# PEER feed-forward on the Vector engine: gate normalisation, expert ranking and their milestones interleaved with the shallow gather loop

A Trainium2 kernel in raw Bass, reviewed for correctness before it was run.

## The reference

~~~python
import jax, jax.numpy as jnp
from jax import lax
import numpy as np
D_MODEL = 2048
BATCH = 1
SEQ = 512
DEPTH = 1
DEC_BATCH = 1
DEC_SEQ = 32
PAST_LEN = 128
CHUNK = 64
Q_BLOCK = 128
EPS = 1e-6
NEG_INF = -1e30
N_MOD = 6
MLA_HEADS = 8
QK_NOPE = 128
QK_ROPE = 64
V_HEAD = 128
KV_LORA = 512
ROPE_THETA = 10000.0
FOX_HEADS = 8
FOX_HEAD_DIM = 128
FORGET_BIAS_INIT = 2.0
PEER_HEADS = 8
N_KEYS = 128
N_EXPERTS = N_KEYS * N_KEYS
PEER_QDIM = 256
PEER_TOPK = 16
PEER_BLOCK = 128
MLA_Q_COLS = MLA_HEADS * (QK_NOPE + QK_ROPE)
FOX_COLS = FOX_HEADS * FOX_HEAD_DIM
SPLIT_0 = MLA_Q_COLS
SPLIT_1 = SPLIT_0 + KV_LORA
SPLIT_2 = SPLIT_1 + QK_ROPE
SPLIT_3 = SPLIT_2 + 3 * FOX_COLS
SPLIT_4 = SPLIT_3 + FOX_HEADS
SPLIT_5 = SPLIT_4 + D_MODEL
IN_COLS = SPLIT_5 + D_MODEL
kernel_name = "mla_fox_peer_streaming_encoder_step"
def rms_norm(x, g):
    x32 = x.astype(jnp.float32)
    y = x32 * lax.rsqrt(jnp.mean(x32 * x32, axis=-1, keepdims=True) + EPS)
    return (y * g.astype(jnp.float32)).astype(x.dtype)
def modulate(x, g, shift, scale):
    return rms_norm(x, g) * (1 + scale[:, None, :]) + shift[:, None, :]
def rope(x, pos):
    half = QK_ROPE // 2
    inv = 1.0 / (ROPE_THETA ** (jnp.arange(0, QK_ROPE, 2, dtype=jnp.float32) / QK_ROPE))
    ang = pos.astype(jnp.float32)[:, None] * inv[None, :]
    cos = jnp.cos(ang)[None, :, None, :]
    sin = jnp.sin(ang)[None, :, None, :]
    x32 = x.astype(jnp.float32)
    x1, x2 = x32[..., :half], x32[..., half:]
    return jnp.concatenate([x1 * cos - x2 * sin, x1 * sin + x2 * cos], axis=-1).astype(x.dtype)
def block_attention(q, k, v, q_pos, k_pos, chunk_causal, f_q=None, f_k=None):
    b, sq, h, dk = q.shape
    scale = dk ** -0.5
    def attend(args):
        qb, pb, fb = args
        s = jnp.einsum('bqhd,bkhd->bhqk', qb, k).astype(jnp.float32) * scale
        if f_k is not None:
            s = s + (jnp.swapaxes(fb, 1, 2)[..., :, None] - jnp.swapaxes(f_k, 1, 2)[..., None, :])
        if chunk_causal:
            ok = (pb[:, None] // CHUNK) >= (k_pos[None, :] // CHUNK)
        else:
            ok = pb[:, None] >= k_pos[None, :]
        s = jnp.where(ok, s, NEG_INF)
        p = jax.nn.softmax(s, axis=-1).astype(v.dtype)
        return jnp.einsum('bhqk,bkhd->bqhd', p, v)
    if sq > Q_BLOCK and sq % Q_BLOCK == 0:
        nb = sq // Q_BLOCK
        to_blocks = lambda a: jnp.moveaxis(a.reshape((b, nb, Q_BLOCK) + a.shape[2:]), 1, 0)
        fb = None if f_q is None else to_blocks(f_q)
        out = lax.map(attend, (to_blocks(q), q_pos.reshape(nb, Q_BLOCK), fb))
        return jnp.moveaxis(out, 0, 1).reshape(b, sq, h, -1)
    return attend((q, q_pos, f_q))
def mla_mixer(q_cols, ckv, kr, pos, cache_lat, cache_kr, kv_norm_g, w_ukv):
    b, s, _ = q_cols.shape
    q = q_cols.reshape(b, s, MLA_HEADS, QK_NOPE + QK_ROPE)
    q = jnp.concatenate([q[..., :QK_NOPE], rope(q[..., QK_NOPE:], pos)], axis=-1)
    lat = rms_norm(ckv, kv_norm_g)
    k_r = rope(kr[:, :, None, :], pos)[:, :, 0, :]
    lat_all = jnp.concatenate([cache_lat, lat], axis=1)
    kr_all = jnp.concatenate([cache_kr, k_r], axis=1)
    n_keys = lat_all.shape[1]
    kv = jnp.einsum('blc,ce->ble', lat_all, w_ukv).reshape(b, n_keys, MLA_HEADS, QK_NOPE + V_HEAD)
    k_nope, v = kv[..., :QK_NOPE], kv[..., QK_NOPE:]
    k = jnp.concatenate([k_nope, jnp.broadcast_to(kr_all[:, :, None, :], (b, n_keys, MLA_HEADS, QK_ROPE))], axis=-1)
    k_pos = jnp.arange(n_keys, dtype=jnp.int32)
    o = block_attention(q, k, v, pos, k_pos, True)
    return o.reshape(b, s, MLA_HEADS * V_HEAD), lat, k_r
def fox_mixer(qkv, f_logit, f_bias, pos, cache_k, cache_v, cache_logf):
    b, s, _ = qkv.shape
    past = cache_k.shape[1]
    qkv = qkv.reshape(b, s, 3, FOX_HEADS, FOX_HEAD_DIM)
    q, k, v = qkv[:, :, 0], qkv[:, :, 1], qkv[:, :, 2]
    logf = jax.nn.log_sigmoid(f_logit.astype(jnp.float32) + f_bias.astype(jnp.float32))
    k_all = jnp.concatenate([cache_k, k], axis=1)
    v_all = jnp.concatenate([cache_v, v], axis=1)
    f_all = jnp.cumsum(jnp.concatenate([cache_logf.astype(jnp.float32), logf], axis=1), axis=1)
    k_pos = jnp.arange(past + s, dtype=jnp.int32)
    o = block_attention(q, k_all, v_all, pos, k_pos, False, f_all[:, past:], f_all)
    return o.reshape(b, s, FOX_COLS), k, v, logf
def peer_ffn(h, w_q, keys1, keys2, u_tab, v_tab):
    b, s, d = h.shape
    t = b * s
    hf = h.reshape(t, d)
    q = (hf @ w_q).reshape(t, PEER_HEADS, PEER_QDIM).astype(jnp.float32)
    half = PEER_QDIM // 2
    s1 = jnp.einsum('thd,nd->thn', q[..., :half], keys1.astype(jnp.float32))
    s2 = jnp.einsum('thd,nd->thn', q[..., half:], keys2.astype(jnp.float32))
    v1, i1 = lax.top_k(s1, PEER_TOPK)
    v2, i2 = lax.top_k(s2, PEER_TOPK)
    cand = (v1[..., :, None] + v2[..., None, :]).reshape(t, PEER_HEADS, PEER_TOPK * PEER_TOPK)
    cidx = (i1[..., :, None] * N_KEYS + i2[..., None, :]).reshape(t, PEER_HEADS, PEER_TOPK * PEER_TOPK)
    sc, sel = lax.top_k(cand, PEER_TOPK)
    expert = jnp.take_along_axis(cidx, sel, axis=-1)
    gate = jax.nn.softmax(sc, axis=-1)
    pad = (-t) % PEER_BLOCK
    nb = (t + pad) // PEER_BLOCK
    hb = jnp.pad(hf, ((0, pad), (0, 0))).reshape(nb, PEER_BLOCK, d)
    eb = jnp.pad(expert, ((0, pad), (0, 0), (0, 0))).reshape(nb, PEER_BLOCK, PEER_HEADS, PEER_TOPK)
    gb = jnp.pad(gate, ((0, pad), (0, 0), (0, 0))).reshape(nb, PEER_BLOCK, PEER_HEADS, PEER_TOPK)
    def expert_block(args):
        hx, ex, gx = args
        a = jnp.einsum('td,thkd->thk', hx, u_tab[ex]).astype(jnp.float32)
        w = (gx * jax.nn.gelu(a, approximate=False)).astype(hx.dtype)
        return jnp.einsum('thk,thkd->td', w, v_tab[ex])
    out = lax.map(expert_block, (hb, eb, gb)).reshape(nb * PEER_BLOCK, d)[:t]
    return out.reshape(b, s, d)
def trunk_layer(x, c, cache_lat, cache_kr, cache_k, cache_v, cache_logf,
                w_ada, b_ada, norm1_g, w_in, fox_fbias, kv_norm_g, w_ukv, w_o_mla, w_o_fox,
                w_out, norm2_g, peer_wq, peer_keys1, peer_keys2, peer_u, peer_v):
    b, s, _ = x.shape
    past = cache_lat.shape[1]
    pos = past + jnp.arange(s, dtype=jnp.int32)
    mod = jax.nn.silu(c) @ w_ada + b_ada
    shift1, scale1, gate1, shift2, scale2, gate2 = jnp.split(mod, N_MOD, axis=-1)
    h = modulate(x, norm1_g, shift1, scale1)
    proj = h @ w_in
    q_mla, ckv, kr, qkv_fox, f_logit, g_mla, g_fox = jnp.split(
        proj, [SPLIT_0, SPLIT_1, SPLIT_2, SPLIT_3, SPLIT_4, SPLIT_5], axis=-1)
    o_mla, lat_new, kr_new = mla_mixer(q_mla, ckv, kr, pos, cache_lat, cache_kr, kv_norm_g, w_ukv)
    o_fox, k_new, v_new, logf_new = fox_mixer(qkv_fox, f_logit, fox_fbias, pos, cache_k, cache_v, cache_logf)
    merged = jax.nn.sigmoid(g_mla) * (o_mla @ w_o_mla) + jax.nn.sigmoid(g_fox) * (o_fox @ w_o_fox)
    x = x + gate1[:, None, :] * (merged @ w_out)
    h2 = modulate(x, norm2_g, shift2, scale2)
    x = x + gate2[:, None, :] * peer_ffn(h2, peer_wq, peer_keys1, peer_keys2, peer_u, peer_v)
    return x, (lat_new, kr_new, k_new, v_new, logf_new)
def setup_inputs(seed: int = 0) -> dict:
    key = jax.random.key(seed)
    ks = jax.random.split(key, 32)
    nrm = lambda k, shape, sc: jax.random.normal(k, shape, jnp.float32) * sc
    d = D_MODEL
    return {
        'x_prompt': nrm(ks[0], (BATCH, SEQ, d), 1.0),
        'x_sample': nrm(ks[1], (DEC_BATCH, DEC_SEQ, d), 1.0),
        'c_prompt': nrm(ks[2], (BATCH, d), 1.0),
        'c_sample': nrm(ks[3], (DEC_BATCH, d), 1.0),
        'cache_mla_latent': nrm(ks[4], (DEPTH, DEC_BATCH, PAST_LEN, KV_LORA), 1.0),
        'cache_mla_krope': nrm(ks[5], (DEPTH, DEC_BATCH, PAST_LEN, QK_ROPE), 1.0),
        'cache_fox_k': nrm(ks[6], (DEPTH, DEC_BATCH, PAST_LEN, FOX_HEADS, FOX_HEAD_DIM), 1.0),
        'cache_fox_v': nrm(ks[7], (DEPTH, DEC_BATCH, PAST_LEN, FOX_HEADS, FOX_HEAD_DIM), 1.0),
        'cache_fox_logf': jax.nn.log_sigmoid(nrm(ks[8], (DEPTH, DEC_BATCH, PAST_LEN, FOX_HEADS), 1.0) + FORGET_BIAS_INIT),
        'w_ada': nrm(ks[9], (DEPTH, d, N_MOD * d), 0.5 * d ** -0.5),
        'b_ada': nrm(ks[10], (DEPTH, N_MOD * d), 0.02),
        'norm1_g': 1.0 + nrm(ks[11], (DEPTH, d), 0.02),
        'w_in': nrm(ks[12], (DEPTH, d, IN_COLS), d ** -0.5),
        'fox_fbias': FORGET_BIAS_INIT + nrm(ks[13], (DEPTH, FOX_HEADS), 0.5),
        'kv_norm_g': 1.0 + nrm(ks[14], (DEPTH, KV_LORA), 0.02),
        'w_ukv': nrm(ks[15], (DEPTH, KV_LORA, MLA_HEADS * (QK_NOPE + V_HEAD)), KV_LORA ** -0.5),
        'w_o_mla': nrm(ks[16], (DEPTH, MLA_HEADS * V_HEAD, d), (MLA_HEADS * V_HEAD) ** -0.5),
        'w_o_fox': nrm(ks[17], (DEPTH, FOX_COLS, d), FOX_COLS ** -0.5),
        'w_out': nrm(ks[18], (DEPTH, d, d), d ** -0.5),
        'norm2_g': 1.0 + nrm(ks[19], (DEPTH, d), 0.02),
        'peer_wq': nrm(ks[20], (DEPTH, d, PEER_HEADS * PEER_QDIM), d ** -0.5),
        'peer_keys1': nrm(ks[21], (DEPTH, N_KEYS, PEER_QDIM // 2), (PEER_QDIM // 2) ** -0.5),
        'peer_keys2': nrm(ks[22], (DEPTH, N_KEYS, PEER_QDIM // 2), (PEER_QDIM // 2) ** -0.5),
        'peer_u': nrm(ks[23], (DEPTH, N_EXPERTS, d), d ** -0.5),
        'peer_v': nrm(ks[24], (DEPTH, N_EXPERTS, d), 1.0),
        'final_g': 1.0 + nrm(ks[25], (d,), 0.02),
    }
def reference(x_prompt, x_sample, c_prompt, c_sample, cache_mla_latent, cache_mla_krope,
              cache_fox_k, cache_fox_v, cache_fox_logf, w_ada, b_ada, norm1_g, w_in, fox_fbias,
              kv_norm_g, w_ukv, w_o_mla, w_o_fox, w_out, norm2_g, peer_wq, peer_keys1, peer_keys2,
              peer_u, peer_v, final_g):
    xp, xs = x_prompt, x_sample
    bp = xp.shape[0]
    states_p, states_s = [], []
    for l in range(DEPTH):
        w = (w_ada[l], b_ada[l], norm1_g[l], w_in[l], fox_fbias[l], kv_norm_g[l], w_ukv[l],
             w_o_mla[l], w_o_fox[l], w_out[l], norm2_g[l], peer_wq[l], peer_keys1[l],
             peer_keys2[l], peer_u[l], peer_v[l])
        xp, st_p = trunk_layer(xp, c_prompt,
                               jnp.zeros((bp, 0, KV_LORA), xp.dtype),
                               jnp.zeros((bp, 0, QK_ROPE), xp.dtype),
                               jnp.zeros((bp, 0, FOX_HEADS, FOX_HEAD_DIM), xp.dtype),
                               jnp.zeros((bp, 0, FOX_HEADS, FOX_HEAD_DIM), xp.dtype),
                               jnp.zeros((bp, 0, FOX_HEADS), jnp.float32), *w)
        xs, st_s = trunk_layer(xs, c_sample, cache_mla_latent[l], cache_mla_krope[l],
                               cache_fox_k[l], cache_fox_v[l], cache_fox_logf[l], *w)
        states_p.append(st_p)
        states_s.append(st_s)
    sp = [jnp.stack([st[i] for st in states_p]) for i in range(5)]
    ss = [jnp.stack([st[i] for st in states_s]) for i in range(5)]
    y_prompt = rms_norm(xp, final_g)
    y_sample = rms_norm(xs, final_g)
    return (y_prompt, y_sample, sp[0], sp[1], sp[2], sp[3], sp[4], ss[0], ss[1], ss[2], ss[3], ss[4])
_drawn_inputs = setup_inputs
def setup_inputs(seed=0):
    import zlib
    import numpy as np
    out = dict(_drawn_inputs(seed))
    spreads = {}
    factors = {'cache_mla_krope': 2.912,
     'cache_fox_logf': 20.399,
     'norm1_g': 2.987,
     'kv_norm_g': 2.995,
     'final_g': 7.396,
     'norm2_g': 2.872}
    for name, (base, spread) in spreads.items():
        noise = np.random.default_rng([zlib.crc32(name.encode()), seed]).standard_normal(out[name].shape)
        drawn = base * np.exp(spread * noise) if base else spread * noise
        out[name] = __import__('jax').numpy.asarray(drawn.astype(out[name].dtype))
    for name, factor in factors.items():
        out[name] = (out[name] * factor).astype(out[name].dtype)
    return out
~~~

## The kernel before

This version passed the check below.

Parts that the change does not touch are left out, as marked.

~~~python
import numpy as np
import concourse.bass as bass
from concourse import mybir
from contextlib import ExitStack
D, TP, TS, PAST = 2048, 512, 32, 128
T = TP + TS
P = 128
KC = D // P
NH, HD, ROPE, LORA = 8, 128, 64, 512
NKEY = T + PAST
QT = TP // P
NT = QT + 1
WG = (2 * P, 2 * P + TS)
CG = (0, 2 * P, T)
KHALF = NKEY // 2
CHUNK = 64
EPS = 1e-6
NEG = -1e30
SC_MLA = float(HD + ROPE) ** -0.5
SC_FOX = float(HD) ** -0.5
PH, NK, TOPK = 8, 128, 16
SLOTS = PH * TOPK
RING = 4
FB = 8
GR = 4
LAPS = 3
HB = 6
N_MOD = 6 * KC
ADA_A = 2 * KC
CKV, KRF, FOXV, MLAV = 4, 1, 8, 2
B_CKV = ADA_A
B_KRF = B_CKV + CKV
B_MLAV = B_KRF + KRF
B_MLA = B_MLAV + MLAV
B_FOXV = B_MLA + 4 * NH
B_FOX = B_FOXV + FOXV
B_MERGE = B_FOX + 4 * NH
B_OUT = B_MERGE + 4 * KC
B_WQ = B_OUT + 2 * KC
B_UT = B_WQ + KC
DN = 2
TD = DN * P
TURN = 37
NB = B_UT + NK * NK // P
GT = ((0, 1), (2, 3, 4))
KT = ((0, 1), (0, 1, 2, 3, 4, 5))
SEQ, AT, UNIT = list(range(ADA_A)), {}, {}
def place(g, kind, j, b):
    AT[g, kind, j] = len(SEQ)
    SEQ.append(b)
def unit(*key):
    UNIT[key] = len(UNIT)
# ... lines 53 to 102 left out
S_UT = len(SEQ)
MG = KC * WG[1] + 4 * WG[1]
SC_AT = (((2, 0), (2, 128)), ((2, 0), (3, 0), (4, 0)))
SC_W = ((128, 256), (384, 512, TS + PAST))
PR_AT = ((0, 128), (0, 384, 896))
PR_W = 384 + 512 + TS + PAST
# ... lines 109 to 122 left out
def build(nc, wstream, x_t, c_t, c_rows, b_ada, g1, g2, kvg, final_g, fbias, lat_cache, kr_cache, kf_cache, vf_cache,
          logf_cache, keys, peer_u, peer_v, aug_ones, consts, outs):
    F32, U32 = mybir.dt.float32, mybir.dt.uint32
    ACT, ALU, AX = mybir.ActivationFunctionType, mybir.AluOpType, mybir.AxisListType
    (y_p, y_s, lat_p, kr_p, kf_p, vf_p, lf_p, lat_s, kr_s, kf_s, vf_s, lf_s) = outs
    clay, cw = const_layout()
    aug_q_dram = nc.dram_tensor("aug_q", (NH, 2, T), F32).ap()
    kT_dram = nc.dram_tensor("kT_dram", (NH, P, WG[0]), F32).ap()
    x2_dram = nc.dram_tensor("x2_dram", (2, P, D), F32).ap()
    dots_dram = nc.dram_tensor("dots_dram", (NK * NK, TD), F32).ap()
    aug_k_dram = nc.dram_tensor("aug_k", (NH, 2, NKEY), F32).ap()
    with ExitStack() as ctx:
        def sb(name, shape, dt=F32):
            return ctx.enter_context(nc.sbuf_tensor(name, shape, dt))
        def sem(name):
            return ctx.enter_context(nc.semaphore(name))
# ... lines 139 to 168 left out
        F_W = WG[1] + PAST
# ... lines 170 to 173 left out
        crow = late[:, 0:2 * D].rearrange("p (g n) -> p g n", g=2)
        h2_acc = [late[:, t * D:(t + 1) * D] for t in range(2)]
        g2b = late[:, 2 * D:3 * D]
        fgb = sb("fgb", [P, D])
# ... lines 178 to 189 left out
        NC = TOPK * TOPK
        class Routing:
            def __init__(self, nt, width):
                at = [0]
                def route(w, pat, dt=None, **kw):
                    x = arena[:, at[0]:at[0] + w]
                    at[0] += w
                    assert at[0] <= offs["latT"]
                    return (x if dt is None else x.bitcast(dt)).rearrange(pat, **kw)
                nl = 2 * nt
                self.q = route(2 * width, "p (b t) -> p b t", b=2)
# ... lines 201 to 242 left out
        SL = NT * SLOTS
# ... lines 244 to 248 left out
        quads = [ctx.enter_context(nc.psum_tensor(f"pq{i}", [P, D], F32)) for i in range(2)]
# ... lines 250 to 292 left out
        ss_free = [sem(f"ss_free{j}") for j in range(LAPS)]
        sort_ok, last_ps, last_ok, need_ok = sem("sort_ok"), sem("last_ps"), sem("last_ok"), sem("need_ok")
        dots_seen = sem("dots_seen")
        zero_ok, zero_out = sem("zero_ok"), sem("zero_out")
        s_clear = sem("s_clear")
        tok_ps, tok_ok, x2_out = sem("tok_ps"), sem("tok_ok"), sem("x2_out")
        dot_ok, gelu_ok = sem("dot_ok"), sem("gelu_ok")
        acc_ok, sum_ps = sem("acc_ok"), sem("sum_ps")
        y_pre, y_ss, y_rs, y_ok, y_rs2 = sem("y_pre"), sem("y_ss"), sem("y_rs"), sem("y_ok"), sem("y_rs2")
        y_out = sem("y_out")
        block = ctx.enter_context(nc.Block())
        NSMALL = 7
        A_PARTS = ((0, ADA_A // 4 - 2), (ADA_A // 4 - 2, ADA_A // 4))
        def later(i):
            return not isinstance(i, int) or i > 0
        def unit_done(key):
            return UNIT[key] + 1
        def unit_bank(key):
            return UNIT[key] % 2
        def unit_free(key):
            return UNIT[key] // 2
        NU = len(UNIT)
        QS, TRIPS = TS * SLOTS // P, NK // 4
        S_COL = QT * SLOTS
        T_H2S, T_FIN0, T_GELU_S, T_RANKED, T_LAST = 8, 13, 22, 11, 18
        BATCHES = [(r, t) for t in (2, 3) for r in range(TOPK)]
        ORDER = ([("u", 0, c) for c in range(SLOTS)] + [("u", 1, c) for c in range(SLOTS)]
                 + [("v", 0, c) for c in range(SLOTS)] + [("x", 0, 0)]
                 + [("v", 1, c) for c in range(SLOTS // 2)] + [("u", QT, c) for c in range(QS)]
                 + [("v", 1, c) for c in range(SLOTS // 2, SLOTS)] + [("x", 1, 0)]
                 + [("v", QT, c) for c in range(QS)]
                 + [("v", t, FB * r + e) for r, t in BATCHES for e in range(FB)])
        TAIL = len(ORDER) - DN * SLOTS
        N_LAST, N_NEED = TAIL - 98, TAIL - 45
        uses = [0] * (GR + RING)
        N_WIDE = TAIL + 5 * FB
        ENTRY = []
        for n, (kind, t, c) in enumerate(ORDER):
            slot = n % GR if n < N_WIDE else (n - N_WIDE) % (GR + RING)
            ENTRY.append((kind, t, c, slot, uses[slot]))
            uses[slot] += 1
        @block.sync
        def _(sp):
            for n, b in enumerate(SEQ):
                sp.wait_ge(w_used[n % RING], n // RING + 1)
                sp.dma_start(ring[:, n % RING, :], wstream[b]).then_inc(w_in[n % RING], 16)
            with sp.Fori(0, TRIPS) as i:
                for j in range(4):
                    n = S_UT + j
                    sp.wait_ge(w_used[n % RING], i + (n // RING + 1))
                    sp.dma_start(ring[:, n % RING, :], wstream[i * 4 + (B_UT + j)]).then_inc(w_in[n % RING], 16)
        @block.tensor
        def _(pe):
            def mm(out, lhsT, rhs, start=True, stop=True):
                return nc.tensor.matmul(out, lhsT, rhs, start=start, stop=stop)
            def tr(out, in_):
                p = in_.shape[0]
                return nc.tensor.transpose(out, in_, ident[0:p, 0:p])
# ... lines 351 to 372 left out
            for t0, t1 in A_PARTS:
                with pe.Fori(t0, t1) as i:
                    for j in range(4):
                        ada_row(0, j, i, pb[2 + j][0:2, 0:P])
# ... lines 377 to 480 left out
            def scores_fox(g, h):
# ... lines 482 to 491 left out
                for i, t in enumerate(GT[g]):
# ... lines 493 to 496 left out
                    else:
                        parts = [(0, CG[1], kA[:, h % 2, :], 0)] if g == 1 else []
                        parts.append((own, (t + 1) * P, kn[:, 0:(t + 1) * P - own], own))
                    for c0, c1, keys_of, at in parts:
                        mm(ps[:, c0:c1], qn[:, q], keys_of, True, False)
# ... lines 502 to 660 left out
            def dense(t0, t1):
                with pe.Fori(t0, t1) as i:
                    for j in range(4):
                        n = S_UT + j
# ... lines 665 to 700 left out
        def _(act):
# ... lines 702 to 711 left out
            AFFINE = (((0, slice(0, WG[0]), 0),), ((1, slice(0, 2 * P), 0), (1, slice(2 * P, WG[1]), 1)))
            def norm(n, scale0, parts, coef):
                with act.Fori(0, KC) as k:
                    act.wait_ge(hn_ok, n * KC + k + 1)
                    act.wait_ge(cf_ok, coef)
# ... lines 717 to 741 left out
            root(0, 0, T)
            with act.Fori(*A_PARTS[1]) as i:
                rows_trip(i)
            norm(0, 0, AFFINE[0] + AFFINE[1], 1)
# ... lines 746 to 989 left out
            def keep_x2(t):
                act.wait_ge(tok_ps, t + 1)
                to_sbuf(h2_acc[t])
                act.wait_ge(tok_ok, t + 1)
                act.dma_start(x2_dram[t], h2_acc[t]).then_inc(x2_out, 16)
            def keep_g2():
                act.wait_ge(tok_ps, 3)
                to_sbuf(g2b)
            def keep_h2(t):
                act.wait_ge(tok_ps, t + 4)
                act.wait_ge(x2_out, 32)
                to_sbuf(h2_acc[t])
            mixers(0)
            merge(0)
            act.dma_start(fgb[:, :], final_g.to_broadcast([P, D])).then_inc(fg_in, 16)
            root(1, CG[0], CG[1])
            norm(1, 3 * KC, AFFINE[0], 2)
            queries(0, {3: lambda: keep_x2(0), 6: lambda: keep_x2(1), 9: keep_g2, 12: lambda: keep_h2(0)})
            keep_h2(1)
            act.wait_ge(smx_in, 1)
            ga = gates[:, 0:2 * SLOTS]
            a(ga, ga, ACT.Exp).then_inc(smx_ok, 1)
            mixers(1)
            merge(1)
            root(2, CG[1], CG[2])
            norm(2, 3 * KC, AFFINE[1], 2)
            act.wait_ge(s_clear, 1)
            queries(1, {})
            def dense_out(i, first=False):
                for j in range(4):
                    act.wait_ge(a_ps, 4 * i + j + 1)
                    if not first or j >= 2:
                        act.wait_ge(a_st[j % 2], 32 * i + 16 * (j // 2))
                    a(stage[:, j % 2, :], pb[j % 2][:, 0:TD], ACT.Gelu).then_inc(a_free[j % 2], 1)
                    act.wait_ge(a_free[j % 2], 2 * i + j // 2 + 2)
                    act.dma_start(dots_dram[bass.ds(P * (4 * i + j), P), :], stage[:, j % 2, :]).then_inc(a_st[j % 2], 16)
            act.wait_ge(zero_out, 16 * NH)
            gelu(1, SLOTS, SLOTS)
            dense_out(0, True)
            with act.Fori(1, 3) as i:
                dense_out(i)
            act.wait_ge(smx_in, 2)
            gb = gates[:, 2 * SLOTS:SL]
            a(gb, gb, ACT.Exp).then_inc(smx_ok, 1)
            with act.Fori(3, T_H2S) as i:
                dense_out(i)
            act.wait_ge(tok_ps, 6)
            act.wait_ge(rt_used, 2 * PH)
            act.wait_ge(route_ok, 2)
            to_sbuf(h2_s, TS, (0, 32, 64, 96))
            def finish(n, t, y):
                m = rows(t)
                act.wait_ge(y_pre, n + 1)
                a(sq_junk[0:m, :], y[0:m, :], ACT.Square, accum_out=stat[0:m, 0, t:t + 1])
                act.drain().then_inc(y_ss, 1)
                act.wait_ge(y_rs, n + 1)
                a(stat[0:m, 1, t:t + 1], stat[0:m, 1, t:t + 1], ACT.Sqrt).then_inc(y_rs2, 1)
            def store(n, t, y):
                act.wait_ge(y_ok, n + 1)
                dst = y_p[0, t * P:(t + 1) * P, :] if t < QT else y_s[0, :, :]
                act.dma_start(dst, y[0:rows(t), :]).then_inc(y_out, 16)
            with act.Fori(T_H2S, T_FIN0) as i:
                dense_out(i)
            finish(0, 0, h2_acc[0])
            with act.Fori(T_FIN0, T_GELU_S) as i:
                dense_out(i)
            store(0, 0, h2_acc[0])
            gelu(2, S_COL, QS)
            with act.Fori(T_GELU_S, TRIPS) as i:
                dense_out(i)
            for n, t in enumerate((2, 3, QT)):
# ... lines 1061 to 1063 left out
            to_sbuf(g2b_s, bank=0)
            for n, t, y in ((1, 1, h2_acc[1]), (2, QT, x2_tok[QT]), (3, 2, x2_tok[2]), (4, 3, x2_tok[3])):
                finish(n, t, y)
                store(n, t, y)
            act.wait_ge(y_out, 16 * NT)
        @block.vector
        def _(dve):
# ... lines 1071 to 1076 left out
            def mod_block(idx):
# ... lines 1078 to 1088 left out
                dve.drain()
                v.tensor_scalar(mod[:, idx, :], msum[:, 0, :], bad[:, idx:idx + 1], None, ALU.add)
                dve.drain()
            def norm(n, parts):
# ... lines 1093 to 1099 left out
            def scaled(n, groups):
                dve.wait_ge(rstd_ok, n + 1)
                with dve.Fori(0, KC) as k:
                    for g in groups:
                        last = v.tensor_tensor(hg[g][:, bass.ds(k, 1), :].rearrange("p o t -> p (o t)"),
# ... lines 1105 to 1107 left out
            def coefs(g, scale0):
                v.tensor_scalar(cf[:, :, :], mod[:, scale0:scale0 + KC, :], 1.0, None, ALU.add)
                dve.drain()
                v.tensor_tensor(cf[:, :, :], cf[:, :, :], g[:, :].rearrange("p (k o) -> p k o", o=1).to_broadcast([P, KC, 2]), ALU.mult)
# ... lines 1112 to 1122 left out
            for t0, t1 in A_PARTS:
# ... lines 1124 to 1137 left out
                else:
                    with dve.Fori(t0, t1) as i:
                        mod_out(4, i, 4 * i, pb[6][:, 0:8])
            dve.drain()
            dve.wait_ge(small_in, 16 * NSMALL)
            coefs(g1T, KC)
            def rotate(dst, g, n):
# ... lines 1145 to 1150 left out
                dve.drain().then_inc(rope_ok, 1)
            def latents(g, fill):
                tiles, t0, nt, w = GT[g], GT[g][0], len(GT[g]), WG[g]
                ts = slice(t0, t0 + nt)
# ... lines 1155 to 1165 left out
                fc = slice(t0 * NH, (t0 + nt) * NH)
                v.tensor_scalar(fw[:, 1, fc], fw[:, 0, fc], -1.0, None, ALU.mult)
                v.tensor_scalar(fw[:, 4, fc], fw[:, 0, fc], 0.0, None, ALU.min)
                dve.drain()
                v.tensor_tensor(fw[:, 1, fc], fw[:, 1, fc], fw[:, 0, fc], ALU.max)
# ... lines 1171 to 1182 left out
                dve.drain().then_inc(logf_ok, 1)
                fill(1)
                dve.wait_ge(cum_ps, g + 1)
                v.tensor_copy(frow[:, 0, 0:2 * P], pb[5][0:NH, 0:2 * P])
# ... lines 1187 to 1191 left out
                dve.drain()
                v.tensor_scalar(frow[:, 1, 0:fw_], frow[:, 0, 0:fw_], -1.0, None, ALU.mult)
                dve.drain().then_inc(frow_ok, 1)
            def row_max(g, n, mask, scale):
# ... lines 1196 to 1209 left out
                dve.drain()
                v.tensor_scalar(stat[:, 2, ts], stat[:, 2, ts], -scale, None, ALU.mult)
                dve.drain().then_inc(mx_ok, 1)
            def divide(g, n):
# ... lines 1214 to 1217 left out
                for i, t in enumerate(GT[g]):
                    m, at = rows(t), PR_AT[g][i]
                    pr = prob[0:m, at:at + SC_W[g][i]]
                    v.tensor_scalar(pr, pr, stat[0:m, 3, t:t + 1], None, ALU.mult)
                dve.drain().then_inc(prob_ok, 1)
            def mixers(g, fill):
                fill(14)
                latents(g, fill)
                if g == 0:
                    dve.wait_ge(crow_ok, 1)
                fill(8)
                for i in range(NH):
                    if g == 0:
                        for q in range(2):
                            mod_block(2 * KC + 2 * i + q)
                    rotate(qr[:, 0:WG[g]], g, 9 * g + i + 2)
                    fill(3)
                    row_max(g, head(g, i), cn["mask_mla"], SC_MLA)
                    fill(1)
                    divide(g, head(g, i))
                    fill(12 if i == NH // 2 - 1 else 5)
                fill(12)
                for i in range(NH):
                    if g == 0:
                        for q in range(2):
                            mod_block(3 * KC + 2 * i + q)
                    row_max(g, head(g, i, True), cn["mask_fox"], 1.0)
                    fill(1)
                    divide(g, head(g, i, True))
                    fill(22 if i == NH // 2 - 1 else 7)
                dve.wait_ge(o_ok, 2 * NH * (g + 1) + 1)
            def merge(g, j):
# ... lines 1250 to 1273 left out
            def second_norm(g):
# ... lines 1275 to 1278 left out
                scaled(1 + g, (g,))
            def top16(src, rest, val, ind):
                n = len(src)
                for q in range(n):
                    v.max(val[q][:, 0:8], src[q])
                dve.drain()
                for q in range(n):
                    v.max_index(ind[q][:, 0:8], val[q][:, 0:8], src[q])
                    v.match_replace(rest[q], val[q][:, 0:8], src[q], -3.0e38)
                dve.drain()
                for q in range(n):
                    v.max(val[q][:, 8:16], rest[q])
                dve.drain()
                for q in range(n):
                    v.max_index(ind[q][:, 8:16], val[q][:, 8:16], rest[q])
                dve.drain()
            def route(g, fill):
# ... lines 1296 to 1300 left out
                for h in range(PH):
# ... lines 1302 to 1312 left out
                          [r.sc_v[:, t, :] for t in range(nt)], [r.sel[:, t, :] for t in range(nt)])
                    v.tensor_tensor(part_of(gates, h), r.sc_v, r.sc_v[:, :, 0:1].to_broadcast([P, nt, TOPK]), ALU.subtract)
                    v.tensor_scalar(r.sel_a, r.sel, 4, None, ALU.logical_shift_right)
                    v.tensor_scalar(r.sel_b, r.sel, 15, None, ALU.bitwise_and)
                    dve.drain()
                    v.tensor_copy(r.sel_f[:, 0], r.sel_a)
                    v.tensor_copy(r.sel_f[:, 1], r.sel_b)
                    dve.drain()
                    iota = cn["iota"].rearrange("p (a b j) -> p a b j", a=1, b=1).to_broadcast(full)
                    for s in range(2):
                        v.tensor_tensor(r.hots[s], r.sel_f[:, s].rearrange("p t (k o) -> p t k o", o=1).to_broadcast(full),
                                        iota, ALU.is_equal)
                    dve.drain()
                    for s in range(2):
                        v.tensor_tensor(r.hots[s], r.hots[s],
                                        r.top_if[:, :, s, :].rearrange("p t (o j) -> p t o j", o=1).to_broadcast(full), ALU.mult)
                    dve.drain()
                    for s in range(2):
                        v.reduce_sum(r.sel_f[:, s], r.hots[s], AX.X)
                    dve.drain()
                    v.scalar_tensor_tensor(r.ex_f, r.sel_f[:, 0], float(NK), r.sel_f[:, 1], ALU.mult, ALU.add)
                    dve.drain()
                    v.tensor_copy(part_of(experts, h), r.ex_f)
                    dve.drain()
                    fill(3)
                dve.drain().then_inc(smx_in, 1)
                if g == 1:
                    for q in range(1, 4):
                        v.tensor_copy(experts[32 * q:32 * q + 32, S_COL:S_COL + 32], experts[0:TS, S_COL + 32 * q:S_COL + 32 * q + 32])
                    dve.drain()
                dve.drain().then_inc(route_ok, 1)
            def normalize_gates(g):
                t0, nt = GT[g][0], len(GT[g])
                gs = gsum[:, t0 * PH:(t0 + nt) * PH]
                gk = gates[:, t0 * SLOTS:(t0 + nt) * SLOTS].rearrange("p (h k) -> p h k", k=TOPK)
                dve.wait_ge(smx_ok, g + 1)
                v.reduce_sum(gs, gk, AX.X)
                dve.drain()
                v.reciprocal(gs, gs)
                dve.drain()
                v.tensor_tensor(gk, gk, gs.rearrange("p (h o) -> p h o", o=1).to_broadcast([P, nt * PH, TOPK]), ALU.mult)
                dve.drain()
                if g == 1:
                    for q in range(1, 4):
                        v.tensor_copy(gates[32 * q:32 * q + 32, S_COL:S_COL + 32], gates[0:TS, S_COL + 32 * q:S_COL + 32 * q + 32])
                    dve.drain()
            def sort_by_expert():
                full = [P, PH, TOPK, TOPK]
                iota = cn["iota"]
# ... lines 1362 to 1365 left out
                def over_slot(x):
                    return heads(x).rearrange("p h (k o) -> p h k o", o=1).to_broadcast(full)
                def by_rank(x):
                    return x.rearrange("p (r h) -> p h r", h=PH)
                def split(ex):
                    v.tensor_scalar(ex_u, ex, 7, None, ALU.logical_shift_right)
                    v.tensor_scalar(ex_v, ex, NK - 1, None, ALU.bitwise_and)
                    dve.drain()
                    v.tensor_copy(ex_i1, ex_u)
                    v.tensor_copy(ex_i2, ex_v)
                    dve.drain()
                def turned():
                    v.tensor_copy(ex_u, ex_all)
                    dve.drain()
                    v.tensor_scalar(ex_u, ex_u, NK - 1, None, ALU.bitwise_and)
                    dve.drain()
                    v.tensor_copy(ex_all, ex_u)
                    dve.drain()
                for t in range(DN):
                    cols = slice((2 + t) * SLOTS, (3 + t) * SLOTS)
                    out = ranked[:, t * SLOTS:(t + 1) * SLOTS]
                    split(experts[:, cols])
                    v.scalar_tensor_tensor(ex_all, ex_i2, float(TURN), ex_i1, ALU.mult, ALU.add)
                    dve.drain()
                    turned()
                    v.scalar_tensor_tensor(ex_all, ex_all, float(NK), ex_i2, ALU.mult, ALU.add)
                    dve.drain()
                    v.scalar_tensor_tensor(heads(ex_key), heads(ex_all), float(TOPK),
                                           iota.rearrange("p (o k) -> p o k", o=1).to_broadcast([P, PH, TOPK]), ALU.mult, ALU.add)
                    dve.drain()
                    v.tensor_tensor(hot_g, over_slot(ex_key), over_rank(ex_key), ALU.is_gt)
                    dve.drain()
                    v.reduce_sum(heads(ex_rank), hot_g, AX.X)
                    dve.drain()
                    v.tensor_tensor(hot_g, over_rank(ex_rank),
                                    iota.rearrange("p (a k o) -> p a k o", a=1, o=1).to_broadcast(full), ALU.is_equal)
                    dve.drain()
                    v.tensor_tensor(hot_e, hot_g, over_rank(ex_all), ALU.mult)
                    v.tensor_tensor(hot_g, hot_g, over_rank(gates[:, cols]), ALU.mult)
                    dve.drain()
                    v.reduce_sum(by_rank(out), hot_e, AX.X)
                    v.reduce_sum(by_rank(gate_r), hot_g, AX.X)
                    dve.drain()
                    v.tensor_copy(gates[:, cols], gate_r)
                    v.tensor_copy(experts[:, cols], out)
                    dve.drain()
                    split(experts[:, cols])
                    v.tensor_scalar(ex_all, ex_i2, float(NK - TURN), None, ALU.mult)
                    dve.drain()
                    v.tensor_tensor(ex_all, ex_all, ex_i1, ALU.add)
                    dve.drain()
                    turned()
                    v.scalar_tensor_tensor(experts[:, cols], ex_all, float(NK), ex_i2, ALU.mult, ALU.add)
                    v.scalar_tensor_tensor(at_dot[:, t * SLOTS:(t + 1) * SLOTS], out, float(TD),
                                           cn["token"][:, t:t + 1].to_broadcast([P, SLOTS]), ALU.mult, ALU.add)
                    dve.drain()
                dve.drain().then_inc(sort_ok, 1)
            def last_experts():
                dve.wait_ge(last_ps, 1)
                v.reduce_max(last_of[:, :], pb[4][:, 0:DN * P].rearrange("p (t n) -> p t n", t=DN), AX.X)
                dve.drain().then_inc(last_ok, 1)
            def needed_blocks():
                dve.wait_ge(last_ps, 2)
                v.reduce_max(last_f[:, :], pb[5][0:DN, 0:P].rearrange("p (r h) -> p r h", h=PH), AX.X)
                dve.drain()
                v.tensor_copy(last_u[:, :], last_f[:, :])
                dve.drain()
                v.tensor_scalar(last_u[:, :], last_u[:, :], 8, None, ALU.logical_shift_right)
                dve.drain()
                v.tensor_copy(last_f[:, :], last_u[:, :])
                dve.drain()
                v.tensor_scalar(need[:, :], last_f[:, :], 16.0, 16.0, ALU.mult, ALU.add)
                dve.drain().then_inc(need_ok, 1)
            def weights(n, c0, w):
                dve.wait_ge(gelu_ok, n + 1)
                v.tensor_tensor(wts[:, c0:c0 + w], wts[:, c0:c0 + w], gates[:, c0:c0 + w], ALU.mult)
                dve.drain()
            def arrived(n):
                kind, t, c, slot, use = ENTRY[n]
                dve.wait_ge(g_in[slot], 16 * (use + 1))
                return slots[slot], slot
# ... lines 1447 to 1451 left out
            def add_row(n, acc):
# ... lines 1453 to 1455 left out
                if ENTRY[n][2] == 0:
                    v.tensor_scalar(acc, row, w, None, ALU.mult)
                else:
                    v.scalar_tensor_tensor(acc, row, w, acc, ALU.mult, ALU.add)
                dve.drain().then_inc(g_used[slot], 1)
            def finish_var(n, t):
                m = rows(t)
                dve.wait_ge(y_ss, n + 1)
# ... lines 1464 to 1467 left out
                dve.drain().then_inc(y_rs, 1)
            def finish_scale(n, t, y):
                m = rows(t)
                dve.wait_ge(fg_in, 16)
                dve.wait_ge(y_rs2, n + 1)
                v.scalar_tensor_tensor(y[0:m, :], y[0:m, :], stat[0:m, 1, t:t + 1], fgb[0:m, :], ALU.mult, ALU.mult).then_inc(y_ok, 1)
            def residual(n, t):
                row, slot = arrived(n)
                y = h2_acc[t]
                v.tensor_tensor(y, y, g2b, ALU.mult)
                dve.drain()
                v.tensor_tensor(y, y, row, ALU.add).then_inc(g_used[slot], 1)
                dve.drain().then_inc(y_pre, 1)
            def shallow():
                n = 0
                for t in range(2):
                    for c in range(SLOTS):
                        dot_product(n, h2_acc[t])
                        n += 1
                        if c == SLOTS - 1:
                            dve.drain().then_inc(dot_ok, 1)
                        yield n
                for t in range(2):
                    weights(t, t * SLOTS, SLOTS)
                    for c in range(SLOTS):
                        if t == 1 and c == SLOTS // 2:
                            dve.wait_ge(tok_ok, 6)
                            for q in range(QS):
                                dot_product(n, h2_s)
                                n += 1
                                if q == QS - 1:
                                    dve.drain().then_inc(dot_ok, 1)
                                yield n
                        add_row(n, h2_acc[t])
                        n += 1
                        yield n
                    residual(n, t)
                    n += 1
                    yield n
                weights(2, S_COL, QS)
                for c in range(QS):
                    add_row(n, acc_s)
                    n += 1
                    yield n
                dve.drain().then_inc(acc_ok, 1)
                assert n == TAIL
            peer = shallow()
            def take(n):
                for _ in range(n):
                    next(peer)
            def rest(after):
                for n in peer:
                    for step in after.get(n, ()):
                        step()
            def nothing(n):
                pass
            mixers(0, nothing)
            for j in range(KC):
                merge(0, j)
            v.memset(rstd[:, :], 0.0)
            for j in range(KC):
                add_out(0, j)
            second_norm(0)
            route(0, nothing)
            normalize_gates(0)
            dve.wait_ge(zero_out, 16 * NH)
            mixers(1, take)
            for j in range(KC):
                merge(1, j)
                take(8)
            for j in range(KC):
                add_out(1, j)
                take(2)
            second_norm(1)
            dve.wait_ge(proj, unit_done((1, "wq", 0)))
            v.memset(routing[1].s_head[:, :, 2, :, :], 0.0)
            dve.drain().then_inc(s_clear, 1)
            route(1, take)
            take(10)
            normalize_gates(1)
            sort_by_expert()
            x0 = 3 * SLOTS + 1
            rest({x0 + 56: [lambda: finish_var(0, 0)], x0 + 60: [lambda: finish_scale(0, 0, h2_acc[0])],
                  N_LAST: [last_experts], N_NEED: [needed_blocks]})
            def tail(i, steps):
                lap = i % LAPS
                dve.wait_ge(ss_in[lap], 16 * FB * (i // LAPS + 1))
                r, t = BATCHES[i]
                c = t * SLOTS + FB * r
                if t == 3 and r == 0:
                    for j in range(2):
                        dve.wait_ge(a_free[j], NK // 2 + 1)
                v.tensor_tensor(wts[:, c:c + FB], got[:, lap, :], gates[:, c:c + FB], ALU.mult)
                dve.drain().then_inc(ss_free[lap], 1)
                for e in range(FB):
                    add_row(TAIL + FB * i + e, acc_of[t])
                    for step in steps.get(e, ()):
                        step()
            def last_sum(t):
                y = x2_tok[t]
                acc = acc_of[t]
                v.tensor_tensor(acc, acc, g2b, ALU.mult)
                dve.drain()
                v.tensor_tensor(y, y, acc, ALU.add)
                dve.drain().then_inc(y_pre, 1)
            def sample_sum():
                y, tmp = x2_tok[QT][0:TS, :], quads[0][0:TS, :]
                dve.wait_ge(sum_ps, 1)
# ... lines 1576 to 1579 left out
                dve.drain().then_inc(y_pre, 1)
            steps = {8: {0: [lambda: finish_var(1, 1)], 4: [lambda: finish_scale(1, 1, h2_acc[1])]}, 11: {0: [sample_sum]},
                     12: {0: [lambda: finish_var(2, QT)], 4: [lambda: finish_scale(2, QT, x2_tok[QT])]},
                     15: {FB - 1: [lambda: last_sum(2)]},
                     16: {3: [lambda: finish_var(3, 2)], 7: [lambda: finish_scale(3, 2, x2_tok[2])]}}
            for i in range(len(BATCHES)):
                tail(i, steps.get(i, {}))
            last_sum(3)
            finish_var(4, 3)
            finish_scale(4, 3, x2_tok[3])
        @block.gpsimd
        def _(pool):
# ... lines 1592 to 1594 left out
            def gather_row(n):
# ... lines 1596 to 1599 left out
                else:
                    col = t * SLOTS + c
                    g.indirect_dma_start(out=slots[slot], out_offset=None, in_=peer_u if kind == "u" else peer_v,
                                         in_offset=bass.IndirectOffsetOnAxis(ap=experts[:, col:col + 1], axis=0)).then_inc(g_in[slot], 16)
            def dots_ready(i):
# ... lines 1605 to 1610 left out
            def gather_dot(i, e):
                r, t = BATCHES[i]
                c = (t - 2) * SLOTS + FB * r + e
                g.indirect_dma_start(out=got[:, i % LAPS, e:e + 1], out_offset=None, in_=dots_dram.rearrange("e (t o) -> (e t) o", o=1),
                                     in_offset=bass.IndirectOffsetOnAxis(ap=at_dot[:, c:c + 1], axis=0)).then_inc(ss_in[i % LAPS], 16)
            pool.wait_ge(route_ok, 1)
            pool.wait_ge(proj, unit_done((0, "wq", KC - 1)))
            pool.wait_ge(tok_ps, 5)
            for n in range(TAIL):
                if ENTRY[n][1] == QT and ENTRY[n][2] == 0:
                    pool.wait_ge(route_ok, 2)
# ... lines 1622 to 1626 left out
            for i in range(len(BATCHES)):
                for e in range(FB):
                    if TAIL + FB * i + e == N_WIDE + GR:
                        pool.wait_ge(a_ps, NK)
                    gather_row(TAIL + FB * i + e)
                    if i + 1 < len(BATCHES):
                        if e == 0:
# ... lines 1634 to 1637 left out
def kernel(**inp):
    import concourse.bacc as bacc
    from concourse.bass_utils import run_bass_kernel_spmd
    x = {k: np.ascontiguousarray(v) for k, v in inp.items()}
# ... lines 1642 to 1715 left out
    const("ident", np.eye(P, dtype=np.float32))
    const("stack", (i[:, None] % TS == i[None, :]).astype(np.float32))
    const("band", (i[:, None] <= np.arange(TP)[None, :]).astype(np.float32))
    const("mask_mla", np.where(i[:, None] // CHUNK >= i[None, :] // CHUNK, 0.0, NEG).astype(np.float32))
    const("mask_fox", np.where(i[:, None] >= i[None, :], 0.0, NEG).astype(np.float32))
    const("iota", np.broadcast_to(np.arange(TOPK, dtype=np.float32), (P, TOPK)))
    const("ones", np.ones((P, P), np.float32))
    const("token", (np.arange(NT)[None, :] * P + i[:, None]).astype(np.float32))
    inv = (1.0 / (np.float32(10000.0) ** (np.arange(0, ROPE, 2, dtype=np.float32) / ROPE))).astype(np.float32)
    pos = np.concatenate([np.arange(TP), PAST + np.arange(TS)]).astype(np.float32)
    ang = (inv[:, None] * pos[None, :]).astype(np.float32)
    const("cos", np.concatenate([np.cos(ang), np.cos(ang)]))
    const("sin", np.concatenate([-np.sin(ang), np.sin(ang)]))
    arrays = {
# ... lines 1730 to 1736 left out
        "kvg": x["kv_norm_g"],
        "final_g": x["final_g"][None],
        "fbias": x["fox_fbias"],
        "lat_cache": feat(x["cache_mla_latent"][0, 0]),
# ... lines 1741 to 1755 left out
    args = {k: nc.dram_tensor(k, a.shape, f32, kind="ExternalInput").ap() for k, a in arrays.items()}
    outs = [nc.dram_tensor(f"out{j}", s, f32, kind="ExternalOutput").ap() for j, s in enumerate(shapes)]
# ... lines 1758 to 1761 left out
~~~

## The change

The change stops the Vector engine from running the second group's gate normalisation and the expert sort as one long block while gathered rows queue up. `sort_by_expert` becomes a generator cut into short steps. `rest(after)` runs one step after every second row from row 434 on, with gate normalisation at row 432 and the other milestones at fixed row numbers. The Scalar engine's Exp and the trip milestones `T_H2S`, `T_RANKED` and `T_LAST` move to match, and `route` now consumes seven rows per head instead of three.

~~~diff
--- before.py
+++ after.py
@@ -313,18 +313,19 @@
             return UNIT[key] // 2
         NU = len(UNIT)
         QS, TRIPS = TS * SLOTS // P, NK // 4
         S_COL = QT * SLOTS
-        T_H2S, T_FIN0, T_GELU_S, T_RANKED, T_LAST = 8, 13, 22, 11, 18
+        T_GATES, T_H2S, T_FIN0, T_RANKED, T_LAST, T_GELU_S = 9, 10, 13, 18, 21, 22
         BATCHES = [(r, t) for t in (2, 3) for r in range(TOPK)]
         ORDER = ([("u", 0, c) for c in range(SLOTS)] + [("u", 1, c) for c in range(SLOTS)]
                  + [("v", 0, c) for c in range(SLOTS)] + [("x", 0, 0)]
                  + [("v", 1, c) for c in range(SLOTS // 2)] + [("u", QT, c) for c in range(QS)]
                  + [("v", 1, c) for c in range(SLOTS // 2, SLOTS)] + [("x", 1, 0)]
                  + [("v", QT, c) for c in range(QS)]
                  + [("v", t, FB * r + e) for r, t in BATCHES for e in range(FB)])
         TAIL = len(ORDER) - DN * SLOTS
-        N_LAST, N_NEED = TAIL - 98, TAIL - 45
+        N_GATES, N_VAR0, N_SCALE0, N_LAST, N_NEED = 432, 450, 470, 510, 540
+        SORT_STEPS = 22
         uses = [0] * (GR + RING)
         N_WIDE = TAIL + 5 * FB
         ENTRY = []
         for n, (kind, t, c) in enumerate(ORDER):
@@ -1025,14 +1026,14 @@
                     act.dma_start(dots_dram[bass.ds(P * (4 * i + j), P), :], stage[:, j % 2, :]).then_inc(a_st[j % 2], 16)
             act.wait_ge(zero_out, 16 * NH)
             gelu(1, SLOTS, SLOTS)
             dense_out(0, True)
-            with act.Fori(1, 3) as i:
+            with act.Fori(1, T_GATES) as i:
                 dense_out(i)
             act.wait_ge(smx_in, 2)
             gb = gates[:, 2 * SLOTS:SL]
             a(gb, gb, ACT.Exp).then_inc(smx_ok, 1)
-            with act.Fori(3, T_H2S) as i:
+            with act.Fori(T_GATES, T_H2S) as i:
                 dense_out(i)
             act.wait_ge(tok_ps, 6)
             act.wait_ge(rt_used, 2 * PH)
             act.wait_ge(route_ok, 2)
@@ -1333,9 +1334,9 @@
                     v.scalar_tensor_tensor(r.ex_f, r.sel_f[:, 0], float(NK), r.sel_f[:, 1], ALU.mult, ALU.add)
                     dve.drain()
                     v.tensor_copy(part_of(experts, h), r.ex_f)
                     dve.drain()
-                    fill(3)
+                    fill(7)
                 dve.drain().then_inc(smx_in, 1)
                 if g == 1:
                     for q in range(1, 4):
                         v.tensor_copy(experts[32 * q:32 * q + 32, S_COL:S_COL + 32], experts[0:TS, S_COL + 32 * q:S_COL + 32 * q + 32])
@@ -1386,40 +1387,52 @@
                     out = ranked[:, t * SLOTS:(t + 1) * SLOTS]
                     split(experts[:, cols])
                     v.scalar_tensor_tensor(ex_all, ex_i2, float(TURN), ex_i1, ALU.mult, ALU.add)
                     dve.drain()
+                    yield
                     turned()
                     v.scalar_tensor_tensor(ex_all, ex_all, float(NK), ex_i2, ALU.mult, ALU.add)
                     dve.drain()
+                    yield
                     v.scalar_tensor_tensor(heads(ex_key), heads(ex_all), float(TOPK),
                                            iota.rearrange("p (o k) -> p o k", o=1).to_broadcast([P, PH, TOPK]), ALU.mult, ALU.add)
                     dve.drain()
+                    yield
                     v.tensor_tensor(hot_g, over_slot(ex_key), over_rank(ex_key), ALU.is_gt)
                     dve.drain()
+                    yield
                     v.reduce_sum(heads(ex_rank), hot_g, AX.X)
                     dve.drain()
+                    yield
                     v.tensor_tensor(hot_g, over_rank(ex_rank),
                                     iota.rearrange("p (a k o) -> p a k o", a=1, o=1).to_broadcast(full), ALU.is_equal)
                     dve.drain()
+                    yield
                     v.tensor_tensor(hot_e, hot_g, over_rank(ex_all), ALU.mult)
                     v.tensor_tensor(hot_g, hot_g, over_rank(gates[:, cols]), ALU.mult)
                     dve.drain()
+                    yield
                     v.reduce_sum(by_rank(out), hot_e, AX.X)
                     v.reduce_sum(by_rank(gate_r), hot_g, AX.X)
                     dve.drain()
+                    yield
                     v.tensor_copy(gates[:, cols], gate_r)
                     v.tensor_copy(experts[:, cols], out)
                     dve.drain()
+                    yield
                     split(experts[:, cols])
                     v.tensor_scalar(ex_all, ex_i2, float(NK - TURN), None, ALU.mult)
                     dve.drain()
+                    yield
                     v.tensor_tensor(ex_all, ex_all, ex_i1, ALU.add)
                     dve.drain()
+                    yield
                     turned()
                     v.scalar_tensor_tensor(experts[:, cols], ex_all, float(NK), ex_i2, ALU.mult, ALU.add)
                     v.scalar_tensor_tensor(at_dot[:, t * SLOTS:(t + 1) * SLOTS], out, float(TD),
                                            cn["token"][:, t:t + 1].to_broadcast([P, SLOTS]), ALU.mult, ALU.add)
                     dve.drain()
+                    yield
                 dve.drain().then_inc(sort_ok, 1)
             def last_experts():
                 dve.wait_ge(last_ps, 1)
                 v.reduce_max(last_of[:, :], pb[4][:, 0:DN * P].rearrange("p (t n) -> p t n", t=DN), AX.X)
@@ -1542,14 +1555,15 @@
             dve.wait_ge(proj, unit_done((1, "wq", 0)))
             v.memset(routing[1].s_head[:, :, 2, :, :], 0.0)
             dve.drain().then_inc(s_clear, 1)
             route(1, take)
-            take(10)
-            normalize_gates(1)
-            sort_by_expert()
-            x0 = 3 * SLOTS + 1
-            rest({x0 + 56: [lambda: finish_var(0, 0)], x0 + 60: [lambda: finish_scale(0, 0, h2_acc[0])],
-                  N_LAST: [last_experts], N_NEED: [needed_blocks]})
+            take(4)
+            ranking = sort_by_expert()
+            after = {N_GATES: [lambda: normalize_gates(1)], N_VAR0: [lambda: finish_var(0, 0)],
+                     N_SCALE0: [lambda: finish_scale(0, 0, h2_acc[0])], N_LAST: [last_experts], N_NEED: [needed_blocks]}
+            for k in range(SORT_STEPS):
+                after.setdefault(N_GATES + 2 + 2 * k, []).append(lambda: next(ranking, None))
+            rest(after)
             def tail(i, steps):
                 lap = i % LAPS
                 dve.wait_ge(ss_in[lap], 16 * FB * (i // LAPS + 1))
                 r, t = BATCHES[i]
~~~

## The check

The check is the build for the chip, then a run in the instruction-level simulator with its race detector on. The run must end, and the outputs must be finite and agree with the reference within bounds. The ways it can end:

A. it passes
B. a data race: two accesses to the same memory (SBUF, PSUM or DRAM) that nothing orders, a PSUM bank conflict among them
C. a semaphore race: a wait that different increments can meet, or an increment or clear that is not ordered with a wait and can change what the wait sees
D. deadlock or hang: instructions wait on each other for ever, whether the build finds the cycle, the simulator stops, or the run times out
E. NaN or inf turns up in an output or on the way
F. wrong values: finite, but they differ from the reference by more than the check allows
G. a read of memory that was never written or still holds another tile's data, or an access out of bounds
H. the build refuses the kernel: no space, an operand or instruction that the hardware rules do not allow, or a check of the builder such as low-precision accumulation
I. the chip stops the program with an error

## The review, before the run

**Row numbering.** With SLOTS = 128 and QS = 32, ORDER runs: u0 0–127, u1 128–255, v0 256–383, x0 384, v1 385–448, u-sample 449–480, v1 481–544, x1 545, v-sample 546–577. TAIL is therefore 578. All new milestones (432, 450, 470, 510, 540) lie below it.

**Are the keys still ahead when `rest` starts?** Visible takes are:
- 193 in `mixers(1, take)`, counting the one visible `fill(1)` in `latents`;
- 16·8 in the merges and 16·2 in the output adds;
- 8·7 in `route`, then `take(4)`.

That totals 413. Row 432 is still ahead unless hidden fills add 19 or more, which looks safe.

**Dictionary collisions.** Keys 434 + 2k hit 450 (k = 8) and 470 (k = 18). `after.setdefault(...).append` extends the existing lists, so nothing is lost.

**Gate chain.**
- `smx_in` reaches 2 at the end of `route(1)`. ACT waits for it after trip 8, applies Exp and raises `smx_ok` to 2.
- `normalize_gates(1)` waits for that at row 432. The first sort step follows at 434, so `gates` is normalised before it is permuted.
- The sample gates are needed only by `weights(2, ...)` at row 546. This is safe.

**Row 0 finish.** `y_pre` is raised at row 384 and ACT squares at trip 13. `finish_var` at 450 and `finish_scale` at 470 wait on `y_ss` and `y_rs2`. `store(0, ...)` comes at trip 22. The order is consistent.

**Sort generator: the least trusted place.** The body now holds twelve `yield`s per tile:
1. after the TURN product
2. after `turned()` and the NK product
3. `ex_key`
4. `is_gt`
5. rank sum
6. `is_equal`
7. the two hot products
8. the two `by_rank` sums
9. copies into `gates` and `experts`
10. second `split` and scale
11. add
12. final `experts` and `at_dot` writes

With `for t in range(DN)` and DN = 2, that is 24 yields. The line `dve.drain().then_inc(sort_ok, 1)` stands after the loop, so it is emitted only by the 25th `next`.

The only caller is `for k in range(SORT_STEPS)` with `SORT_STEPS = 22`. No later line drains `ranking`: after `rest(after)` come `tail` and its loop, neither of which mentions it. The 22nd call stops at yield 10 of the second tile.

Three pieces are therefore never emitted:
- the add, and `turned()`;
- the second tile's final `experts` and `at_dot[:, SLOTS:2*SLOTS]`;
- the only increment of `sort_ok`.

The `None` default in `next(ranking, None)` hides too many steps, not too few.

**Consequence.** `sort_ok` stays 0. Its waiters are in omitted lines. They must include the PE work on `ranked` that raises `last_ps`, and very likely Pool before the ranked gathers. `last_experts` at row 510 then blocks on `dve.wait_ge(last_ps, 1)`. PE stops its dense trips around `T_RANKED`, ACT starves on `a_ps`, and `sp` starves on `w_used`. The Trainium skill's page on debugging hangs lists an unsatisfiable semaphore wait as a first cause of this symptom. If nothing waited on `sort_ok`, the second tile would gather through unwritten `at_dot` columns.

**Second suspicion.** With `fill(7)`, rows pass 385 inside `route(1)`, where `weights(1, ...)` waits for `gelu_ok` 2. ACT issues that Gelu only after `queries(1, {})`. If the hidden query code waits for Vector to release per-head score buffers, this also closes a cycle. The outcome would again be a hang.

**Scratch lifetime.** `ex_*`, `hot_*` and `gate_r` must now survive interleaved `add_row` and, from row 449, `dot_product`. Their placement is hidden, and an alias would corrupt values. The ranking drains each step before yielding, so same-engine reads are ordered.

**Other engines.** `h2_s` is still guarded by `tok_ps`, `rt_used` and `route_ok`.

Chances: A 2%, B 1%, C 1%, D 92%, E 0.5%, F 1.5%, G 1%, H 0.5%, I 0.5%.

Forecast: D

## The result

The version deadlocked.

~~~text
DeadlockException: Deadlock detected!
simulate(): machine quiescent with 6 timeline(s) still parked — deadlock:
  core 0 I-14208: parked on SemWait { wait: SyncWait { sync_type: semaphore, id: 218, ant_name: Some("last_ps"), wait_mode: sem_ge_imm, wait_value: Some(1), wait_reg: None }, receive_overhead_ns: 7 }
  core 0 I-14209: parked on DeviceAcquire { device: Engine { engine: DVE, component: WAIT_STAGE }, role: OTHER, parts: DeviceParts { mask: 65535, mode: 0 } }
  core 0 I-17429: parked on SemWait { wait: SyncWait { sync_type: semaphore, id: 200, ant_name: Some("g_used2"), wait_mode: sem_ge_imm, wait_value: Some(129), wait_reg: None }, receive_overhead_ns: 8 }
  core 0 I-19943: parked on SemWait { wait: SyncWait { sync_type: semaphore, id: 106, ant_name: Some("w_used2"), wait_mode: sem_ge_reg, wait_value: None, wait_reg: Some("SP_tmp_757") }, receive_overhead_ns: 0 }
  core 0 I-7105: parked on SemWait { wait: SyncWait { sync_type: semaphore, id: 217, ant_name: Some("sort_ok"), wait_mode: sem_ge_imm, wait_value: Some(1), wait_reg: None }, receive_overhead_ns: 12 }
  core 0 I-9357: parked on SemWait { wait: SyncWait { sync_type: semaphore, id: 206, ant_name: Some("a_ps"), wait_mode: sem_ge_reg, wait_value: None, wait_reg: Some("Activation_tmp_9353") }, receive_overhead_ns: 4 }
  The program has branches, so an instruction said to be still to come may never run.
  Core 0: PE is stuck at I-7105 (EventSemaphore, just before kernel.py:351): sort_ok (Sem217) is 0 and must be >= 1. Nothing found on this core adds to it.
  Core 0: ACT is stuck at I-9357 (RegisterAlu, just before kernel.py:704): a_ps (Sem206) is 72 and must be >= 73. PE I-7138 (Matmult, kernel.py:348) would add 1, but comes 22 instructions after I-7105, where PE is stuck; 7 more instructions would add to it.
  Core 0: DVE is stuck at I-14208 (TensorReduce, kernel.py:1438): last_ps (Sem218) is 0 and must be >= 1. PE I-7107 (Matmult, kernel.py:351) would add 1, but comes 2 instructions after I-7105, where PE is stuck; 1 more instruction would add to it.
  Core 0: SP is stuck at I-19943 (FusedRegOps, just before kernel.py:344): w_used2 (Sem106) is 106 and must be >= 107. PE I-7139 (Drain, just before kernel.py:348) would add 1, but comes 23 instructions after I-7105, where PE is stuck; 1 more instruction would add to it.
  Core 0: PL is stuck at I-17429 (RegisterMove, just before kernel.py:1616): g_used2 (Sem200) is 128 and must be >= 129. DVE I-14212 (Drain, just before kernel.py:1472) would add 1, but comes 3 instructions after I-14208, where DVE is stuck; 53 more instructions would add to it.
~~~

## The repair

A later version passed the same check. Against the failing version:

~~~diff
--- before.py
+++ after.py
@@ -318,19 +318,19 @@
         BATCHES = [(r, t) for t in (2, 3) for r in range(TOPK)]
         ORDER = ([("u", 0, c) for c in range(SLOTS)] + [("u", 1, c) for c in range(SLOTS)]
                  + [("v", 0, c) for c in range(SLOTS)] + [("x", 0, 0)]
                  + [("v", 1, c) for c in range(SLOTS // 2)] + [("u", QT, c) for c in range(QS)]
                  + [("v", 1, c) for c in range(SLOTS // 2, SLOTS)] + [("x", 1, 0)]
                  + [("v", QT, c) for c in range(QS)]
                  + [("v", t, FB * r + e) for r, t in BATCHES for e in range(FB)])
         TAIL = len(ORDER) - DN * SLOTS
         N_GATES, N_VAR0, N_SCALE0, N_LAST, N_NEED = 432, 450, 470, 510, 540
-        SORT_STEPS = 22
+        SORT_STEPS = 25
         uses = [0] * (GR + RING)
         N_WIDE = TAIL + 5 * FB
         ENTRY = []
         for n, (kind, t, c) in enumerate(ORDER):
             slot = n % GR if n < N_WIDE else (n - N_WIDE) % (GR + RING)
             ENTRY.append((kind, t, c, slot, uses[slot]))
             uses[slot] += 1
         @block.sync
         def _(sp):
~~~

## Why

**The fault.** The change turned `sort_by_expert` into a generator. Its body now runs only as far as its caller advances it:

- `for k in range(SORT_STEPS)`
- `after.setdefault(N_GATES + 2 + 2 * k, []).append(lambda: next(ranking, None))`

The loop `for t in range(DN)` contains twelve `yield`s and DN is 2, so there are 24 in all. The line `dve.drain().then_inc(sort_ok, 1)` stands after the loop. Only the 25th `next` reaches it.

`SORT_STEPS = 22` gives 22 calls. The first tile uses 12, and the 22nd stops at the tenth `yield` of the second tile. Everything after that point is missing from the Vector engine's program:

- the add of `ex_i1` and the `turned()` that follows it;
- the second tile's final `experts` columns;
- its `at_dot` columns;
- the `sort_ok` increment.

No later line advances `ranking`. The tool agrees about the increment: `sort_ok (Sem217) is 0 and must be >= 1. Nothing found on this core adds to it.` The root is a missing producer, not a cycle of instructions that all exist.

**How the five engines stop.**

1. PE reaches its `sort_ok` wait at I-7105. The `last_ps` matmul, I-7107, comes two instructions later, so it is never issued.
2. DVE carries on with rows. `peer` yields n after n has been incremented, so key 510 (`N_LAST`) runs once rows 0 to 509 are consumed. There `last_experts` executes `dve.wait_ge(last_ps, 1)` and parks at I-14208. I-14209 is queued behind it, which makes the sixth timeline.
3. ACT waits for `a_ps` 73. By `4 * i + j + 1` that is trip 18, j = 0. The count stands at 72 = 18 × 4, which matches a PE stop at `T_RANKED` = 18.
4. SP waits for `w_used2`. The next addition lies 23 instructions past PE's stop.
5. Pool waits for `g_used2` to go from 128 to 129. The next addition is DVE I-14212, three instructions after DVE's own stop. That fits row 510, since 510 % 4 = 2.

So DVE and ACT wait for PE, SP waits for PE, and Pool waits for DVE. PE waits for an instruction that was never emitted.

**The repair.** `SORT_STEPS = 25` is the only line changed, and 25 is exactly the number needed: 24 calls reach the last `yield`, and one more runs past the loop. The 25th step falls at key 434 + 2·24 = 482, before `N_LAST` at 510, so PE's `last_ps` is not waited for ahead of the increment it depends on.

This is a cure, not a silencing. It also emits the second tile's last writes to `experts` and `at_dot`. An added bare `sort_ok` increment would have let PE pass but left those columns undone (not run).

The pass also shows that the milestones lie ahead of the point where `rest(after)` starts. All 25 keys, from 434 on, had to be met for `sort_ok` to appear.

**Unrelated lines.** `fill(7)`, `take(4)`, the moved Exp, `N_GATES`, `N_VAR0`, `N_SCALE0` and `N_NEED` are the same in the passing version. The `T_RANKED` and `N_LAST` values are the same too. In the failing version they bear on where PE and DVE stop; no value of them would raise `sort_ok`.

**Not settled.** The lines that wait for `sort_ok` are left out. The tool shows the PE waiter, but not whether Pool has one too.

## On a chip

Yes, a chip would hang as well: PE would wait for a semaphore that no instruction in the program raises, and the other engines would stall behind it. This rests on the code, on the tool's message, and on the Trainium skill's page on debugging hangs, which lists unsatisfiable semaphore waits as a cause. No chip run is shown.

## The review in hindsight

The review was right, and the deciding step was a count: "With `for t in range(DN)` and DN = 2, that is 24 yields", set against `SORT_STEPS = 22`, with the `sort_ok` increment reached only by "the 25th `next`". It also predicted the PE, DVE, ACT and SP stops correctly, including `last_experts` blocking at row 510 and PE stopping around `T_RANKED`. Its remark that the `None` default "hides too many steps, not too few" is right: the default swallows the `StopIteration` of a surplus call, while calls that are never made raise nothing with or without it.

One secondary suspicion did not hold. The review left open that `fill(7)` might close a cycle through `gelu_ok` inside `route(1)`. In the failing run DVE got past that point to row 510, and the repaired version keeps `fill(7)` and passes. The review stated it as conditional on hidden code, and the forecast did not lean on it.

## What to carry to other kernels

When straight-line code becomes a generator driven from a table of steps, count the `yield`s times the loop trips and add one for whatever follows the last `yield`. Compare that with the number of `next` calls. A semaphore increment at the end of the generator is the first thing lost when the count is short, and neither `next(gen)` nor `next(gen, None)` complains about steps left over. Check too that the last step is scheduled before the first wait that depends on it.
